# A change to a kernel

A Trainium2 kernel in Tile. Each change is traced through the code before it is run; then its result is given, and at the end why.

## The inputs

From the reference program:

~~~python
D_MODEL = 1024
BATCH = 1
SEQ = 2048
DEPTH = 1
D_MIX = D_MODEL
HEAD_DIM = 64
ATT_WIDTH = D_MIX // 2
N_Q_HEADS = ATT_WIDTH // HEAD_DIM
N_KV_HEADS = 2
Q_WIDTH = N_Q_HEADS * HEAD_DIM
KV_WIDTH = N_KV_HEADS * HEAD_DIM
HY_WIDTH = D_MIX - ATT_WIDTH
HY_ORDER = 2
IN_PROJ_WIDTH = Q_WIDTH + 2 * KV_WIDTH + (HY_ORDER + 1) * HY_WIDTH
D_FF = 4 * D_MODEL
GRID_W = 64
Q_BLOCK = 128
ROPE_THETA = 10000.0
SHORT_CONV = 3
FILTER_EMB = 33
FILTER_HIDDEN = 64
N_DIRS = 2
N_FILT = HY_ORDER * N_DIRS * HY_WIDTH
SHORT_DECAY_PCT = 0.3
LONG_DECAY_PCT = 1.5
DECAY_TARGET = 1e-2
EPS = 1e-6
kernel_name = 'hymba_attn_hyena_encoder'
~~~

The reference program's inputs, by name, type and shape:

~~~text
x: float32 [1, 2048, 1024]
norm1_g: float32 [1, 1024]
w_in: float32 [1, 1024, 2304]
q_norm_g: float32 [1, 64]
k_norm_g: float32 [1, 64]
hy_conv_w: float32 [1, 3, 1536]
hy_conv_b: float32 [1, 1536]
filt_w1: float32 [1, 33, 64]
filt_b1: float32 [1, 64]
filt_w2: float32 [1, 64, 64]
filt_b2: float32 [1, 64]
filt_w3: float32 [1, 64, 64]
filt_b3: float32 [1, 64]
filt_w4: float32 [1, 64, 2048]
filt_freq: float32 [1, 64]
filt_deltas: float32 [1, 2048]
hy_skip_d: float32 [1, 2, 512]
attn_out_g: float32 [1, 512]
hy_out_g: float32 [1, 512]
w_out: float32 [1, 1024, 1024]
norm2_g: float32 [1, 1024]
w_mlp_in: float32 [1, 1024, 4096]
w_mlp_out: float32 [1, 4096, 1024]
final_g: float32 [1024]
~~~

## The kernel

This version passes the check below. Parts that the changes do not touch are left out, as marked.

~~~python
import math
from contextlib import ExitStack
from itertools import chain, islice
import numpy as np
import concourse.bass as bass
import concourse.tile as tile
from concourse import mybir
from concourse.masks import make_identity
F32 = mybir.dt.float32
F32R = mybir.dt.float32r
I32 = mybir.dt.int32
AF = mybir.ActivationFunctionType
# ... lines 13 to 16 left out
P = 128
SEQ = 2048
DM = 1024
NT = SEQ // P
ND = DM // P
HD = 64
NQ = 8
NKV = 2
G = NQ // NKV
QW = NQ * HD
HYW = 512
DFF = 4096
NF = DFF // 256
EPS = 1e-6
RSQRT_BITS = float(0x5F3759DF)
def f32(ap):
    return ap.bitcast(F32)
class Ctx:
    pass
def setup(tc, ctx, a):
# ... lines 37 to 39 left out
    k.cpool = ctx.enter_context(tc.tile_pool(name="cpool", bufs=1))
    k.dram = ctx.enter_context(tc.tile_pool(name="dram", bufs=1, space=DRAM))
# ... lines 42 to 46 left out
    k.cw = k.cpool.tile([P, 3, 12], F32, name="cw")
    k.cb = k.cpool.tile([P, 12], F32, name="cb")
# ... lines 49 to 54 left out
    k.aT_d = k.dram.tile([2, DM, SEQ], F32, name="aT_d")
# ... lines 56 to 62 left out
    k.uw_d = k.dram.tile([3 * HYW // P, P, 2, ND, P], F32, name="uw_d")
# ... lines 64 to 66 left out
    k.u_d = k.dram.tile([3 * HYW, SEQ], F32, name="u_d")
    return k
def aligned(pool, n):
    pool.tile([P, n // 4], F32, name="gap", bufs=1)
def sbuf(k, name, bufs=1, **kw):
    return k.tc.tile_pool(name=name, bufs=bufs, reuse_waits="tile", **kw)
class Banks:
    def __init__(self, k, name, single, double=()):
        self.bufs = {**dict(single), **dict(double)}
# ... lines 76 to 83 left out
    def get(self, tag, name, dtype=F32):
        shape = [P, 2, 512] if tag in self.double else [P, 512]
        return self.pool.tile(shape, dtype, name=name, tag=tag, bufs=self.bufs[tag])
def rstd_steps(k, pool, ssq, n, width, name, got):
# ... lines 88 to 91 left out
    nc.vector.tensor_scalar(out=y[:], in0=ssq, scalar1=1.0 / n, scalar2=EPS, op0=ALU.mult, op1=ALU.add)
# ... lines 93 to 97 left out
    nc.vector.scalar_tensor_tensor(out=e[:], in0=e[:], scalar=-0.5, in1=y[:], op0=ALU.mult, op1=ALU.mult)
    nc.vector.scalar_tensor_tensor(out=r[:], in0=e[:], scalar=1.5, in1=r[:], op0=ALU.add, op1=ALU.mult)
    got.append(r)
def rstd_from_root(*args):
    got = []
    pump(rstd_steps(*args, got), 3)
    return got[0]
def spaced(gen, n):
    for i, _ in enumerate(gen):
# ... lines 107 to 109 left out
def mixed(a, na, b, nb):
    while True:
        for gen, n, other in ((a, na, b), (b, nb, a)):
            for _ in range(n):
                if next(gen, "done") == "done":
# ... lines 115 to 120 left out
def pump(gen, n=1):
    for _ in range(n):
        if gen is None or next(gen, "done") == "done":
            return
def mm3(k, out, l_hi, l_lo, r_hi, r_lo, start, stop):
    mm = k.nc.tensor.matmul
    mm(out, l_hi, r_hi, start=start, stop=False)
    mm(out, l_hi, r_lo, start=False, stop=False)
    return mm(out, l_lo, r_hi, start=False, stop=stop)
def small_tables(k):
    nc, a = k.nc, k.a
    nc.gpsimd.dma_start(out=k.cw[:], in_=a["hy_conv_w"][0].rearrange("w (c p) -> p w c", p=P),
                        allow_slow_non_contiguous=True)
    nc.gpsimd.dma_start(out=k.cb[:], in_=a["hy_conv_b"][0].rearrange("(c p) -> p c", p=P),
                        allow_slow_non_contiguous=True)
    nc.gpsimd.dma_start(out=k.dl[:], in_=a["filt_deltas"][0].rearrange("(c p) -> p c", p=P),
# ... lines 137 to 143 stand in the diff
    root = pa.tile([P, 1], F32, name="root", bufs=1)
    nc.vector.memset(root[:], 1.0)
    nc.scalar.activation(out=root[:], in_=root[:], func=AF.Sqrt)
    k.g1 = k.cpool.tile([P, ND], F32, name="g1")
    nc.scalar.dma_start(out=k.g1[:], in_=a["norm1_g"][0].rearrange("(d p) -> p d", p=P),
                        allow_slow_non_contiguous=True)
    unit = pa.tile([P, HD], F32, name="unit", bufs=1)
    nc.gpsimd.memset(unit[:], 0.0)
    nc.gpsimd.memset(unit[:, 0:1], 1.0)
    W = QW + 2 * NKV * HD
    NH = NQ + NKV
    pw_pool = sbuf(k, "pw")
    pw = pw_pool.__enter__()
# ... lines 157 to 186 stand in the diff
            for d in range(4):
                nc.tensor.transpose(tp[:, d * P:(d + 1) * P], src[:, (d0 + d) * P:(d0 + d + 1) * P], k.ident[:])
            tps.append(tp[:].rearrange("p (d t) -> p d t", t=P))
        for i, c in enumerate(tps):
            nc.scalar.copy(out=hi[:, 4 * i:4 * i + 4], in_=c)
        aT[t] = hi, lo, tps
    def turned_low(t):
# ... lines 194 to 201 stand in the diff
        o = ps.get("qk", "qkv")
        for d in range(ND):
            mm3(k, o[:, :cw], hi[:, d], lo[:, d], wh[:, d, c0:c0 + cw], wl[:, d, c0:c0 + cw], d == 0, d == ND - 1)
        return o
    def heads(o, n):
        return o[:, :n * HD].rearrange("p (h e) -> p h e", e=HD)
    def taken(t, o, i):
        if i == 0:
            y[t] = pa.tile([P, NH, HD], F32, name="y", bufs=2)
            z[t] = pa.tile([P, NH, HD], F32, name="z", bufs=1)
            cs[t] = pa.tile([P, 2, HD], F32, name="cs", bufs=2)
            nc.sync.dma_start(out=cs[t][:], in_=a["rope"][t * P:(t + 1) * P])
        s, n = (slice(0, NQ), NQ) if i == 0 else (slice(NQ, NH), NKV)
        nc.scalar.copy(out=y[t][:, s], in_=heads(o, n))
        nc.scalar.activation(out=z[t][:, s], in_=heads(o, n), func=AF.Square)
        nc.gpsimd.tensor_mul(out=y[t][:, s], in0=y[t][:, s], in1=qkg[:, i:i + 1].to_broadcast([P, n, HD]))
        if i:
            v = pa.tile([P, NKV, HD], F32, name="v")
            nc.scalar.copy(out=v[:], in_=o[:, P:2 * P].rearrange("p (h e) -> p h e", e=HD))
            nc.sync.dma_start(out=k.v_d[t], in_=v[:])
            w[t] = pa.tile([P, NH, HD], F32, name="w", bufs=1)
            nc.gpsimd.tensor_mul(out=w[t][:], in0=y[t][:], in1=cs[t][:, 0:1].to_broadcast([P, NH, HD]))
    def rotation(t):
        ss, got = pa.tile([P, NH], F32, name="ss"), []
        nc.vector.tensor_reduce(out=ss[:], in_=z[t][:], axis=AX.X, op=ALU.add)
        steps = rstd_steps(k, pa, ss[:], HD, NH, "qr", got)
        next(steps)
        yield
        next(steps)
# ... lines 231 to 233 left out
        for ax in range(2):
            nc.vector.tensor_mul(out=zv[:, :, ax], in0=yv[:, :, ax, ::-1],
                                 in1=sv[:, ax].unsqueeze(1).to_broadcast([P, NH, 2, 16]))
        pump(steps)
        nc.vector.tensor_add(out=w[t][:], in0=w[t][:], in1=z.pop(t)[:])
        yield
        nc.vector.tensor_mul(out=w[t][:], in0=w[t][:], in1=got[0][:].unsqueeze(2).to_broadcast([P, NH, HD]))
        yield
        hl[t] = pa.tile([P, NH, 2, HD], F32R, name="hl", bufs=2)
        nc.scalar.copy(out=hl[t][:, :, 0], in_=w[t][:])
        yield
        nc.vector.tensor_sub(out=hl[t][:, :, 1], in0=w[t][:], in1=f32(hl[t][:, :, 0]))
        kk[t] = pa.tile([P, NKV, 2, 2, HD], F32R, name="kk", bufs=2)
        nc.gpsimd.tensor_copy(out=kk[t][:, :, :, 0], in_=f32(hl[t][:, NQ:]))
        nc.gpsimd.tensor_copy(out=kk[t][:, :, 0, 1], in_=f32(hl[t][:, NQ:, 0]))
        nc.gpsimd.tensor_copy(out=kk[t][:, :, 1, 1], in_=unit[:].unsqueeze(1).to_broadcast([P, NKV, HD]))
        for x in (y, w, cs):
            del x[t]
    def turn(t, g):
        tq[g] = ps.get("tq", "tq", F32R)
# ... lines 254 to 256 left out
    def stored(t, g):
        qs = pa.tile([P, 4, P], F32R, name="qs", bufs=3)
        nc.scalar.copy(out=qs[:], in_=f32(tq.pop(g)[:]).rearrange("p (h t) -> p h t", t=P))
        ts = slice(t * P, (t + 1) * P)
        if g < 2:
            dst = k.q_d[4 * g:4 * g + 4, :, ts].rearrange("h p t -> p h t")
        else:
            dst = k.k_d[:, :, :, ts].rearrange("h a p t -> p (h a) t")
        nc.sync.dma_start(out=dst, in_=f32(qs[:]))
# ... lines 266 to 298 stand in the diff
            stored(i - 2, 0)
        if own:
            oq = project(i, *q_cols)
# ... lines 302 to 332 stand in the diff
            taken(i, oq, 0)
        if mine:
            stored(i - 2, 2)
        if own:
            okv[i] = project(i, *kv_cols)
# ... lines 338 to 366 stand in the diff
                if d in UW_VEC:
# ... lines 368 to 430 stand in the diff
        t = pool.tile([P, 512], F32R, name="kt", bufs=bufs)
        k.nc.sync.dma_start(out=f32(t[:]), in_=k.k_d[kv, part, :, b * 512:(b + 1) * 512])
        c.append(t)
    return c
def load_q(k, n):
    kv, t = n // NT, n % NT
    q = k.early.tile([P, G, P], F32R, name="q", bufs=3)
    q2 = k.early.tile([P, G, P], F32R, name="q2", bufs=3)
    src = k.q_d[kv * G:(kv + 1) * G, :, t * P:(t + 1) * P].rearrange("h p t -> p h t")
    k.nc.sync.dma_start(out=f32(q[:]), in_=src)
    k.nc.sync.dma_start(out=f32(q2[:HD]), in_=src[:HD])
    return q, q2
def load_v(k, pool, half):
    v = pool.tile([P, NT // 2, NKV, HD], F32, name="vt", bufs=1)
    t0 = half * NT // 2
    k.nc.sync.dma_start(out=v[:], in_=k.v_d[t0:t0 + NT // 2].rearrange("t p h e -> p t h e"))
    return v
def attention(k, a1, ps, side):
    nc = k.nc
    fold = a1.tile([P, 96], F32, name="fold", bufs=1)[:, :HD + 1]
    nc.vector.memset(fold, 0.0)
    nc.vector.tensor_copy(out=fold[:HD, :HD], in_=k.ident[:HD, :HD])
    nc.vector.memset(fold[HD:, HD:], 1.0)
# ... lines 454 to 457 left out
    def peak(u, i):
        b, h = i // G, i % G
        s = ps.get("sc", "sc")
# ... lines 461 to 463 left out
        k.mark_v = nc.vector.tensor_reduce(out=u.top[:, h, b:b + 1], in_=s[:], axis=AX.X, op=ALU.max, negate=True)
        if i == 15:
            low = a1.tile([P, 16], F32, name="low", bufs=2)[:, :G]
            nc.vector.tensor_reduce(out=low, in_=u.top[:], axis=AX.X, op=ALU.min)
            u.diag = a1.tile([P, G, P], F32R, name="diag", bufs=2)
            nc.vector.tensor_mul(out=u.diag[:], in0=k.ident[:].unsqueeze(1).to_broadcast([P, G, P]),
                                 in1=low.unsqueeze(2).to_broadcast([P, G, P]))
    def shift(u):
        s = ps.get("sc", "sh")
        nc.tensor.matmul(s[:], ones[:], u.diag[:].rearrange("p h t -> p (h t)"), start=True, stop=True)
        nc.scalar.copy(out=u.q2[HD:], in_=s[HD:].rearrange("p (h t) -> p h t", t=P))
    def weights(u, j):
        s = ps.get("st", "st")
        b, c = j // 4, slice(j % 4 * P, (j % 4 + 1) * P)
        hi, lo = kt[u.kv, b]
        nc.tensor.matmul(s[:], lo[:, c], u.q2[:].rearrange("p h t -> p (h t)"), start=True, stop=False)
        nc.tensor.matmul(s[:], hi[:, c], u.q[:].rearrange("p h t -> p (h t)"), start=False, stop=True)
# ... lines 481 to 503 left out
    def finish(u):
# ... lines 505 to 511 left out
        nc.vector.tensor_mul(out=ao[:], in0=fv[:, :, :HD], in1=r.unsqueeze(2).to_broadcast([P, G, HD]))
        nc.sync.dma_start(out=k.att_d[u.t * P:(u.t + 1) * P, u.kv * 256:(u.kv + 1) * 256],
                          in_=ao[:].rearrange("p h e -> p (h e)"))
    def begin(n):
        u = Ctx()
        u.kv, u.t = n // NT, n % NT
        u.q, u.q2 = qs.pop(n)
        if n + 1 < NKV * NT:
            qs[n + 1] = load_q(k, n + 1)
        if n == 0:
            vt.append(load_v(k, a1, 1))
# ... lines 523 to 532 left out
    for step in range(-AHEAD, total + FIN + 1):
        if 0 <= step < total:
            hold.append(weights(units[step // 16], step % 16))
# ... lines 536 to 538 left out
        if i < total:
            if i % 16 == 0:
                units.append(begin(i // 16))
# ... lines 542 to 545 left out
        pump(side, int(due))
# ... lines 547 to 554 left out
            finish(done)
            done = None
    if done:
        finish(done)
    pump(side, 10 ** 6)
LAG, RUN = 2, 8
AHEAD = 22
SH = 2
# ... lines 563 to 569 stand in the diff
NOP = 8
NRAW = 4
def mix_weights(k, pool, part):
    nc, a = k.nc, k.a
    wo, raws = [], []
    for c in range(4):
        r0 = (4 * part + c) * P
        raw = pool.tile([P, DM], F32, name="oraw", tag="raw", bufs=NRAW)
        (nc.scalar if part else nc.sync).dma_start(out=raw[:], in_=a["w_out"][0, r0:r0 + P, :])
        raws.append(raw)
    yield
    for c, raw in enumerate(raws):
        g = k.go[:, 4 * part + c:4 * part + c + 1]
        hi, lo = (k.wa.tile([P, DM], F32R, name="wo", tag="op", bufs=NOP) for _ in range(2))
        nc.scalar.mul(out=hi[:], in_=raw[:], mul=g)
        nc.vector.scalar_tensor_tensor(out=lo[:], in0=raw[:], scalar=g, in1=f32(hi[:]),
                                       op0=ALU.mult, op1=ALU.subtract)
        wo.append((hi, lo))
        yield wo
def mix_setup(k, pool):
# ... lines 590 to 597 left out
    aligned(k.wa, 32)
    k.n2 = k.wa.tile([P, HYW // 8], F32, name="n2")
    src = k.n2_d.rearrange("(g c) -> c g", c=8)
    for c in range(8):
        nc.scalar.dma_start(out=k.n2[c * NT:(c + 1) * NT], in_=src[c:c + 1].to_broadcast([NT, HYW // 8]),
                            allow_slow_non_contiguous=True)
    k.weights = mix_weights(k, pool, 0)
    next(k.weights)
def operand_parts(k, src):
    hi = k.wa.tile([P, 4, P], F32R, name="oh", bufs=2)
    lo = k.wa.tile([P, 4, P], F32R, name="ol", bufs=2)
    k.nc.scalar.copy(out=hi[:], in_=src)
    k.nc.vector.tensor_sub(out=lo[:], in0=src, in1=f32(hi[:]))
    return hi, lo
def att_operands(k, ps, t, got):
# ... lines 613 to 618 left out
    ssq = k.wa.tile([P, 16], F32, name="assq", bufs=2)[:, :1]
    nc.scalar.activation(out=sq[:].rearrange("p c t -> p (c t)"), in_=ax[:], func=AF.Square, accum_out=ssq)
# ... lines 621 to 626 left out
def hy_load(k, n, t):
    first = n < 2
    parts = []
# ... lines 630 to 676 left out
def mix(k, mo, pool, top, ps, wo, mlp):
# ... lines 678 to 683 left out
    tiles = [8 * half + 4 * s + i for half, i, s in order]
# ... lines 685 to 690 left out
        u.parts = hy_load(k, n, u.t)
# ... lines 692 to 703 left out
    def squared(u):
        nc.scalar.activation(out=u.m[:], in_=u.h[:], func=AF.Square, scale=DM ** -0.5, accum_out=u.ssq[:])
    def room(u):
        own = u.n == NT - 1
        u.m = (pool if own else mo).tile([P, DM], F32, name="m", tag="h" if own else "raw", bufs=3 if own else NRAW)
        u.ssq = pool.tile([P, 1], F32, name="r2s", bufs=2)
# ... lines 710 to 719 left out
        nc.scalar.mul(out=u.m[:, 512:], in_=u.h[:, 512:], mul=r[:])
    def turned(u):
        u.tp = ps.get("x", "mt")
        for c in range(2):
            for d in range(4):
                nc.tensor.transpose(u.tp[:, c, d * P:(d + 1) * P], u.m[:, (4 * c + d) * P:(4 * c + d + 1) * P],
                                    k.ident[:])
# ... lines 727 to 754 left out
        for _ in range(min(n, len(sums))):
            sums.pop(0)()
    def cast(n):
        for _ in range(min(n, len(splits))):
# ... lines 759 to 761 left out
    def rest():
        while casts:
            j, i = casts.pop(0)
            hi, lo = k.mh[j][:, i], k.ml[j][:, i]
# ... lines 766 to 823 left out
def mlp_in(k, mo, ps):
    nc, a = k.nc, k.a
    NB = 2 * DFF // 256
    raws, sums, ops, blk, held = {}, {}, {}, {}, {}
    def load(n):
        raws[n] = []
        for i in range(2):
            raw = mo.tile([P, ND, P], F32, name="w1raw", tag="raw", bufs=NRAW)
# ... lines 832 to 851 left out
        nc.scalar.copy(out=op[:, 0], in_=sums[n][p])
# ... lines 853 to 856 left out
    def right(p):
        j = M_SLOT[p]
        nc.sync.dma_start(out=f32(k.ml[j][:]), in_=k.mo_d[j])
        nc.scalar.copy(out=k.mh[j][:], in_=f32(k.ml[j][:]))
        nc.vector.tensor_sub(out=k.ml[j][:], in0=f32(k.ml[j][:]), in1=f32(k.mh[j][:]))
    def tile(name, bufs):
        return held.pop(name, None) or k.mi.tile([P, 512], F32, name=name, bufs=bufs)
    def extra(name, tag, bufs):
        return k.wa.tile([P, 512], F32, name=name, tag=tag, bufs=bufs)
    def add(x, u, name="r", bufs=4, t=None):
# ... lines 867 to 888 left out
    early = []
# ... lines 890 to 903 left out
    held.update((name, tile(name, bufs)) for name, bufs in (("sn", 2), ("u2", 1), ("u4", 1), ("r", 4)))
# ... lines 905 to 913 left out
            b.p1 = tile("sn", 2)
# ... lines 915 to 947 left out
def mlp_out(k, pool, ps):
# ... lines 949 to 955 left out
    held = {"o": [pool.tile([P, DM], F32, name="o", bufs=4)], "wr": [], "ah": [], "x": [], "bh": [], "ar": []}
    def get(name, shape, bufs, dtype=F32):
        if held[name]:
            return held[name].pop()
        return pool.tile(shape, dtype, name=name, bufs=bufs)
    def raw_w():
        return get("wr", [P, 512], WRB)
# ... lines 963 to 971 left out
        held[name] = [new()]
    for t in range(8):
        hs[1, t] = pool.tile([P, DM], F32, name="hs1", bufs=8)
    x1, x2, hraw, wraw, hops, wops, last = {}, {}, {}, {}, {}, {}, {}
    def load_w(t, r, c, f, queue=nc.sync):
        queue.dma_start(out=t[:], in_=w_out[r, f, :, c * 512:(c + 1) * 512])
        return t
    def load(i):
# ... lines 980 to 982 left out
        if p == 3:
            t0, kh = f // 2, f % 2
# ... lines 985 to 998 left out
    def split_w(out, src):
        nc.scalar.copy(out=out[0], in_=src)
        nc.vector.tensor_sub(out=out[1], in0=src, in1=f32(out[0]))
    def prepare(i):
        p, f = steps[i]
        raw = hraw.pop(i)
# ... lines 1005 to 1030 left out
        if p == 5:
            x, = last[f]
            last[f] = [pool.tile([P, 512], F32R, name="x", bufs=2 * NF)[:] for part in range(2)]
# ... lines 1034 to 1037 left out
    def done(p, t, y):
        def add(engine, s, c, x):
            h = hs[s, t][:, c * 512:(c + 1) * 512]
            engine.tensor_add(out=h, in0=x[:], in1=h)
        if p == 1:
            if t % 2 == 0:
                pair = get("o", [P, DM], 4)
                u[t], u[t + 1] = pair[:, :512], pair[:, 512:]
            nc.scalar.copy(out=u[t][:], in_=y[:])
            add(nc.gpsimd, 0, 0, u[t])
        elif p in (6, 7):
            nc.vector.tensor_add(out=u[t][:], in0=y[:], in1=u[t][:])
            add(nc.gpsimd, p - 6, 1, u[t])
            if p == 7:
                add(nc.gpsimd, 1, 0, u[t])
        else:
            for s, c in {4: [(1, 0)], 2: [(0, 0)], 5: [(1, 1), (0, 1)], 3: [(0, 1)]}[p]:
                add(nc.vector, s, c, y)
    def final(s, t):
        h = hs[s, t]
        o = get("o", [P, DM], 4)
        ssq = pool.tile([P, 1], F32, name="fs", bufs=2)
        nc.scalar.activation(out=o[:], in_=h[:], func=AF.Square, accum_out=ssq[:])
        r = rstd_from_root(k, pool, ssq[:], DM, 1, "rf")
        nc.vector.scalar_tensor_tensor(out=o[:], in0=h[:], scalar=r[:], in1=k.gf[:], op0=ALU.mult, op1=ALU.mult)
        r0 = t // 4 * DM + s * 512 + t % 4 * P
# ... lines 1064 to 1068 left out
    for i, (p, f) in enumerate(steps):
        if i == 8:
            nc.sync.dma_start(out=k.gf[:], in_=a["final_g"].unsqueeze(0).to_broadcast([P, DM]))
# ... lines 1072 to 1077 left out
        if f == 0:
            y = [ps.get("y", "y") for t in range(8)]
        h = hops.pop(i)
        for j in range(8):
            lhs = [h[:, part, j * P:(j + 1) * P] for part in range(2)]
            if p == 3:
                t, kb = f // 2, f % 2 * 8 + j
                mm3(k, y[t][:], *lhs, *last[kb], kb == 0, kb == NF - 1)
            else:
                mm3(k, y[j][:], *lhs, *wops[i], f == 0, f == NF - 1)
            if p != 3 and f == NF - 1:
                done(p, j, y[j])
        if p == 3 and f % 2:
            done(p, f // 2, y[f // 2])
            final(0, f // 2)
# ... lines 1093 to 1161 stand in the diff
        if p0 == 0:
            nc.gpsimd.tensor_copy(out=k.hc[:, 1, 0:1], in_=f32(k.hc[:, 0, 0:1]))
        yield
def filter_taps(k, f1, ps):
    nc, a = k.nc, k.a
    w4h = f1.tile([P, 4, HYW], F32R, name="w4h")
    w4l = f1.tile([P, 4, HYW], F32R, name="w4l")
    for c in range(4):
        w4 = f1.tile([P, HYW], F32, name="w4", tag="taps", bufs=3)
        for i in range(2):
            nc.scalar.dma_start(out=w4[i * FH:(i + 1) * FH], in_=a["filt_w4"][0, :, c * HYW:(c + 1) * HYW])
        nc.scalar.copy(out=w4h[:, c], in_=w4[:])
        nc.vector.tensor_sub(out=w4l[:, c], in0=w4[:], in1=f32(w4h[:, c]))
    dl, skip = k.dl, k.skip
    dn = f1.tile([P, 16], F32, name="dn")
    nc.vector.tensor_scalar_mul(out=dn[:], in0=dl[:], scalar1=-1.0)
    nc.vector.tensor_tensor(out=dn[:], in0=dn[:], in1=dl[:], op=ALU.min)
    ab = f1.tile([P, 2, 4, 8], F32, name="ab")
    first = f1.tile([P, 2, 4], F32, name="first")
    for b in range(4):
        s = slice(b * 512, (b + 1) * 512)
        for i in range(2):
            tr = f1.tile([P, 512], F32, name="tr", bufs=2)
            nc.sync.dma_start(out=tr[:], in_=a["trow"][i:i + 1, s].to_broadcast([P, 512]))
            for o in range(2):
                for ct in range(4):
                    ci = o * 8 + i * 4 + ct
                    cs = slice(ct * P, (ct + 1) * P)
                    ex = f1.tile([P, 512], F32, name="ex", bufs=2)
                    nc.scalar.activation(out=ex[:], in_=tr[:], func=AF.Exp, scale=dn[:, ci:ci + 1])
                    d = ps.get("u", "ft")
                    for part, w in enumerate((w4h, w4l)):
                        nc.tensor.matmul(d[:], w[:, o * 2 + i, cs], k.hc[:, i, s], start=part == 0, stop=part == 1)
                    tp = f1.tile([P, 512], F32, name="taps", bufs=3)
# ... lines 1196 to 1198 left out
                    if i == 0 and b == 0:
                        nc.vector.tensor_copy(out=first[:, o, ct:ct + 1], in_=tp[:, 0:1])
                    nc.sync.dma_start(out=k.taps_d[o, cs, i * SEQ + b * 512:i * SEQ + (b + 1) * 512], in_=tp[:])
                    nc.scalar.activation(out=ex[:], in_=tp[:], func=AF.Abs,
                                         accum_out=ab[:, o, ct, 4 * i + b:4 * i + b + 1])
                    yield
    total = f1.tile([P, 2, 4], F32, name="total")
    nc.vector.tensor_reduce(out=total[:], in_=ab[:], axis=AX.X, op=ALU.add)
    nc.vector.tensor_mul(out=skip[:], in0=skip[:], in1=total[:])
    nc.vector.tensor_add(out=first[:], in0=first[:], in1=skip[:])
    for o in range(2):
        nc.sync.dma_start(out=k.taps_d[o, :, 0:1].rearrange("(c p) t -> p c t", p=P), in_=first[:, o].unsqueeze(2),
# ... lines 1211 to 1219 left out
class Tables:
# ... lines 1221 to 1224 left out
        for _ in EDGES:
            self.ahead()
    def ahead(self):
# ... lines 1228 to 1239 left out
class Feed:
    def __init__(self, k, name, table, src, engines, bufs, wait=0, fold=True):
# ... lines 1242 to 1276 left out
    def get(self):
        self.fill()
        self.used += 1
        return self.e.pop(0)
    def close(self):
        self.pool.__exit__(None, None, None)
def unload(k, A, s, n):
# ... lines 1284 to 1287 left out
    copy, scale = ((nc.scalar.copy, nc.scalar.mul), (nc.vector.tensor_copy, nc.vector.tensor_scalar_mul))[n % 2]
# ... lines 1289 to 1307 left out
    for _ in range(3):
        yield
    for _ in range(FEED_F[1] - 1):
# ... lines 1311 to 1313 left out
def filter_dft(k, g1, ps, side):
    nc, a = k.nc, k.a
    A = g1.tile([P, P, P], F32, name="A")[:]
# ... lines 1317 to 1365 left out
def conv(k, o, c1, ps, side):
# ... lines 1367 to 1371 left out
    A = c1.tile([P, P, P], F32, name="A")[:]
# ... lines 1373 to 1397 left out
        nc.scalar.copy(out=Af[:, f], in_=s[:].rearrange("p (g c) -> p g c", c=4))
# ... lines 1399 to 1426 left out
    def turned(gb):
        b = c1.tile([P, 2, 512], F32, name="b", bufs=2)
        for half in range(2):
            tp = ps.get("s", "bt")
            for g in range(4):
                nc.tensor.transpose(tp[:, g * P:(g + 1) * P], A[:, (4 * gb + g) * 2 + half], k.ident[:])
            nc.scalar.copy(out=b[:, half], in_=tp[:])
        return b[:].rearrange("p h (g q m) -> p h q g m", q=2, m=HF)
# ... lines 1435 to 1443 left out
    def parts(gb, z, z2, hl):
# ... lines 1445 to 1455 left out
    for gb in range(16):
# ... lines 1457 to 1464 left out
        pair = ps.get("x", "yo")
# ... lines 1466 to 1472 left out
        nc.scalar.copy(out=odd, in_=yo[:, 1])
# ... lines 1474 to 1491 left out
    pair = ps.get("x", "yo")
# ... lines 1493 to 1514 left out
def dft_tables():
# ... lines 1516 to 1537 left out
    ang = 2.0 * np.pi * (k1 + 32 * k2) / 4096.0
    at = (np.arange(HF) - 63.5)[:, None]
    turns = np.zeros((2, 15, P, P))
    edges = np.zeros((2, 2, P, 2, P))
    for f in range(17):
        cs, sn = np.cos(at * ang[f]), np.sin(at * ang[f])
        if f in EDGES:
            i = f // 16
            edges[0, i, :HF, 0], edges[0, i, HF:, 1] = cs, (-sn if i else sn)
            edges[1, i, :, 0, :HF], edges[1, i, :, 1, HF:] = cs.T, sn.T
        else:
            turns[0, f - 1] = np.concatenate([cs, sn])
# ... lines 1550 to 1554 left out
def rope_table():
    row = np.repeat(np.arange(SEQ // 64, dtype=np.float32), 64)
    col = np.tile(np.arange(64, dtype=np.float32), SEQ // 64)
    half = HD // 2
    inv = np.float32(10000.0) ** (-np.arange(0, half, 2, dtype=np.float32) / np.float32(half))
    inv = inv.astype(np.float32)
    t = np.zeros((SEQ, 2, HD), np.float32)
    for i, pos in enumerate((row, col)):
# ... lines 1563 to 1570 left out
def constants():
    z, t = filter_features()
    return {"rope": rope_table(), "zT": z, "trow": t, **dft_tables()}
INPUTS = ["x", "norm1_g", "w_in", "q_norm_g", "k_norm_g", "hy_conv_w", "hy_conv_b", "filt_w1", "filt_b1",
          "filt_w2", "filt_b2", "filt_w3", "filt_b3", "filt_w4", "filt_freq", "filt_deltas", "hy_skip_d",
          "attn_out_g", "hy_out_g", "w_out", "norm2_g", "w_mlp_in", "w_mlp_out", "final_g"]
def encoder_layer(tc, a):
    with ExitStack() as ctx:
        k = setup(tc, ctx, a)
# ... lines 1580 to 1590 stand in the diff
                    with Banks(k, "ps2", {"st": 2, "sc": 3, "o": 1, "u": 2}) as k.ps:
                        taps = taps_ahead(k, k.ps)
                        attention(k, at, k.ps, chain(islice(spaced(taps, 1), 16), mixed(taps, MA, k.u, MB)))
                k.up.__exit__(None, None, None)
        with sbuf(k, "wa") as k.wa:
            with Banks(k, "ps3", {"s": 4}, {"x": 2}) as ps:
                with sbuf(k, "hp") as hp:
                    side = att_part(k, hp, ps, list(range(NT)))
                    with sbuf(k, "fd") as fd:
                        mix_setup(k, fd)
                        with in_order(tc):
                            filter_dft(k, fd, ps, side)
                    with sbuf(k, "cv") as cv, in_order(tc):
                        conv(k, 0, cv, ps, side)
                        conv(k, 1, cv, ps, side)
                with sbuf(k, "mo") as mo:
                    mlp = mlp_in(k, mo, ps)
                    with sbuf(k, "mx") as mx, sbuf(k, "mt", side="right") as mt, in_order(tc):
                        mix(k, mo, mx, mt, ps, k.wo1, mlp)
                    with sbuf(k, "mi") as k.mi:
                        pump(mlp)
        with sbuf(k, "out") as out, Banks(k, "ps5", {"y": 8}) as ps:
            mlp_out(k, out, ps)
def kernel(**inputs):
# ... lines 1615 to 1623 left out
    a["out"] = nc.dram_tensor("out", (1, SEQ, DM), F32, kind="ExternalOutput").ap()
# ... lines 1625 to 1628 left out
~~~

## The check

Each version is built for the chip and then run in the instruction-level simulator with its race detector on. The run must end, and the outputs must be finite and agree with the reference within bounds. A version can fail by a data race, a semaphore race, a deadlock, NaN or inf, wrong values, a read of memory that it has not written, or a refusal by the build. The simulator fills memory that was never written with NaN and refuses most reads of bytes that still belong to an earlier tile. Tile gives a tile its slot at its first write; tiles of one tag take their slots in the order in which the code first writes them, while other ready work may be reordered; a deadlock over slots is found when the kernel is built.

## Change 1, to the kernel above

~~~diff
--- before.py
+++ after.py
@@ -137,7 +137,6 @@
                         allow_slow_non_contiguous=True)
     nc.gpsimd.dma_start(out=k.skip[:], in_=a["hy_skip_d"][0].rearrange("o (c p) -> p o c", p=P),
                         allow_slow_non_contiguous=True)
-    nc.vector.tensor_scalar_mul(out=k.qkg[:, 0], in0=k.qkg[:, 0], scalar1=HD ** -0.5)
 def qkv_proj(k, pa, ps, side, u):
     nc, a = k.nc, k.a
     x, w_in = a["x"][0], a["w_in"][0]
@@ -157,30 +156,36 @@
     wh = pw.tile([P, ND, W], F32R, name="wh", bufs=1)
     wl = pw.tile([P, ND, W], F32R, name="wl", bufs=1)
     qkg = pa.tile([P, 2, HD], F32, name="qkg", bufs=1)
-    raws = {}
     def load_w(d, c0, c1):
-        raws[d, c0] = pw.tile([P, c1 - c0], F32, name=f"wraw{c0}", bufs=4 if c0 else 3)
-        nc.sync.dma_start(out=raws[d, c0][:], in_=w_in[d * P:(d + 1) * P, c0:c1])
+        nc.sync.dma_start(out=f32(wl[:, d, c0:c1]), in_=w_in[d * P:(d + 1) * P, c0:c1])
     def split_w(d, c0, c1):
-        raw = raws.pop((d, c0))
-        nc.scalar.mul(out=wh[:, d, c0:c1], in_=raw[:], mul=k.g1[:, d:d + 1])
-        nc.vector.scalar_tensor_tensor(out=wl[:, d, c0:c1], in0=raw[:], scalar=k.g1[:, d:d + 1],
+        raw = f32(wl[:, d, c0:c1])
+        nc.scalar.mul(out=wh[:, d, c0:c1], in_=raw, mul=k.g1[:, d:d + 1])
+        nc.vector.scalar_tensor_tensor(out=wl[:, d, c0:c1], in0=raw, scalar=k.g1[:, d:d + 1],
                                        in1=f32(wh[:, d, c0:c1]), op0=ALU.mult, op1=ALU.subtract)
+    ring = k.uf.tile([P, 4, DM], F32, name="xt", tag="X")
     def load_x(t):
-        xt[t] = pw.tile([P, DM], F32, name="xt", bufs=3)
-        nc.sync.dma_start(out=xt[t][:], in_=x[t * P:(t + 1) * P, :])
+        xt[t] = ring[:, t % 4]
+        nc.sync.dma_start(out=xt[t], in_=x[t * P:(t + 1) * P, :])
     def squared(t):
         xs[t] = pa.tile([P, DM], F32, name="xs", bufs=3)
         ssq = pa.tile([P, 1], F32, name="ssq")
-        nc.scalar.activation(out=xs[t][:], in_=xt[t][:], func=AF.Square, accum_out=ssq[:])
+        nc.scalar.activation(out=xs[t][:], in_=xt[t], func=AF.Square, accum_out=ssq[:])
         rs[t] = []
         return rstd_steps(k, pa, ssq[:], DM, 1, "rstd", rs[t])
     def scaled(t):
         r, = rs.pop(t)
-        nc.scalar.mul(out=xs[t][:], in_=xt.pop(t)[:], mul=r[:])
+        nc.scalar.mul(out=xs[t][:], in_=xt.pop(t), mul=r[:])
+        if t + 4 < NT:
+            load_x(t + 4)
     def turned(t):
-        hi = pa.tile([P, ND, P], F32R, name="ah", bufs=2)
-        lo = pa.tile([P, ND, P], F32R, name="al", bufs=2)
+        if t < NT - QT:
+            hi, lo = (pa.tile([P, ND, P], F32R, name=n, bufs=2)[:] for n in ("ah", "al"))
+        else:
+            if t == NT - QT:
+                k.A = k.uf.tile([P, ND, 2, QT * P], F32R, name="A", tag="A")
+            c0 = (t - NT + QT) * P
+            hi, lo = (k.A[:, :, i, c0:c0 + P] for i in range(2))
         tps, src = [], xs.pop(t)
         for d0 in range(0, ND, 4):
             tp = ps.get("tp", "tp")
@@ -194,8 +199,8 @@
         hi, lo, tps = aT[t]
         for i, c in enumerate(tps):
             nc.vector.tensor_sub(out=lo[:, 4 * i:4 * i + 4], in0=c, in1=f32(hi[:, 4 * i:4 * i + 4]))
-        for i, part in enumerate((hi, lo)):
-            nc.sync.dma_start(out=k.aT_d[i, :, t * P:(t + 1) * P].rearrange("(d p) t -> p d t", p=P), in_=f32(part[:]))
+        for i, part in enumerate((hi, lo) if t < NT - QT else ()):
+            nc.sync.dma_start(out=k.aT_d[i, :, t * P:(t + 1) * P].rearrange("(d p) t -> p d t", p=P), in_=f32(part))
     def project(t, c0, c1):
         hi, lo, _ = aT[t]
         cw = c1 - c0
@@ -266,33 +271,42 @@
     xt, xs, rs, aT, y, z, w, cs, hl, kk, tq, okv = ({} for _ in range(12))
     q_cols, kv_cols = (0, QW), (QW, W)
     load_x(0)
-    for d in range(4):
+    pump(side)
+    for d in range(ND):
         load_w(d, *q_cols)
     load_x(1)
-    for d in range(4, ND):
-        load_w(d, *q_cols)
-    for d in range(4):
+    for d in range(ND):
         load_w(d, *kv_cols)
     load_x(2)
-    for d in range(4, ND):
-        load_w(d, *kv_cols)
+    load_x(3)
     nc.gpsimd.dma_start(out=qkg[:, 0], in_=a["q_norm_g"].to_broadcast([P, HD]))
     nc.gpsimd.dma_start(out=qkg[:, 1], in_=a["k_norm_g"].to_broadcast([P, HD]))
-    k.qkg = qkg
     small_tables(k)
-    ahead = {-3: range(3), -2: range(3, 6), -1: range(6, ND)}
-    for i in range(-3, NT + 2):
+    pump(squared(0), 3)
+    for d in range(2):
+        split_w(d, *q_cols)
+    scaled(0)
+    for d in range(2, 4):
+        split_w(d, *q_cols)
+    turned(0)
+    for d in range(4, 6):
+        split_w(d, *q_cols)
+    turned_low(0)
+    pump(squared(1), 3)
+    for d in range(6, ND):
+        split_w(d, *q_cols)
+    scaled(1)
+    pump(squared(2), 3)
+    for i in range(NT + 2):
         norms = rot = iter(())
-        own, mine = 0 <= i < NT, 0 <= i - 2 < NT
+        own, mine = i < NT, 0 <= i - 2 < NT
         tail = i >= NT
-        if 2 < i + 5 < NT:
-            load_x(i + 5)
         if i == NT - 3:
             k.first = load_q(k, 0), {(0, b): load_k(k, k.early, 0, b, 4) for b in range(2)}, load_v(k, k.early, 0)
         if mine:
             turn(i - 2, 0)
         if tail:
-            pump(u, 2)
+            pump(u, 3)
         if 0 <= i - 1 < NT:
             taken(i - 1, okv.pop(i - 1), 1)
         if mine:
@@ -302,31 +316,30 @@
         if 0 <= i - 1 < NT:
             rot = rotation(i - 1)
             next(rot)
-        if 0 <= i + 2 < NT:
+        if i == 0:
+            for d in range(ND):
+                split_w(d, *kv_cols)
+            nc.vector.tensor_scalar_mul(out=qkg[:, 0], in0=qkg[:, 0], scalar1=HD ** -0.5)
+        if i + 2 < NT:
             scaled(i + 2)
         pump(rot)
-        if 0 <= i + 3 < NT:
+        if i + 3 < NT:
             norms = squared(i + 3)
             pump(norms, 2)
         pump(rot)
         pump(norms)
-        for d in ahead.get(i, ()):
-            split_w(d, *q_cols)
         if mine:
             turn(i - 2, 1)
         if tail:
-            pump(u, 2)
+            pump(u, 3)
         pump(rot)
         if mine:
             stored(i - 2, 1)
-        if 0 <= i + 1 < NT:
+        if i + 1 < NT:
             turned(i + 1)
         pump(rot)
-        if 0 <= i + 1 < NT:
+        if i + 1 < NT:
             turned_low(i + 1)
-        if i == 0:
-            for d in range(ND):
-                split_w(d, *kv_cols)
         if mine:
             turn(i - 2, 2)
         if own:
@@ -338,29 +351,29 @@
             del aT[i]
         if i > 0:
             pump(side)
-        pump(u, {NT - 5: 1, NT - 4: 3, NT - 3: 3, NT - 2: 3}.get(i, 0))
+        pump(u, {NT - 6: 1, NT - 5: 3, NT - 4: 3, NT - 3: 4, NT - 2: 4, NT - 1: 5, NT: 10}.get(i, 0))
         if i == NT - 1:
             pw_pool.__exit__(None, None, None)
-            pump(u)
     pump(side, 10 ** 6)
+    aligned(pa, 96)
 def u_proj(k):
     nc, a = k.nc, k.a
     w_in = a["w_in"][0]
     nct = 3 * HYW // P
-    H, NB = 512, 4
+    H, NB = QT * P, NT // QT
     cw, cb = k.cw, k.cb
+    uws = [k.uf.tile([P, 2, ND, P], F32R, name="uw0")[:]]
     def load_a(b, d):
-        t = pu.tile([P, 2, H], F32R, name="aT", bufs=ND)
-        nc.sync.dma_start(out=f32(t[:]), in_=k.aT_d[:, d * P:(d + 1) * P, b * H:(b + 1) * H].rearrange("a p t -> p a t"))
-        return t
-    def load_w(b, ct):
-        w = uws[(b * nct + ct) % 2]
-        if b:
-            nc.sync.dma_start(out=f32(w[:]), in_=k.uw_d[ct])
-            return w, iter(())
-        c0 = 768 + ct * P
-        raw = raws[ct % 2]
-        nc.sync.dma_start(out=raw[:], in_=w_in[:, c0:c0 + P].rearrange("(d p) c -> p d c", p=P))
+        nc.sync.dma_start(out=f32(k.A[:, d]),
+                          in_=k.aT_d[:, d * P:(d + 1) * P, b * H:(b + 1) * H].rearrange("a p t -> p a t"))
+    def load_w(n):
+        w = uws[n % 3]
+        if n >= nct:
+            nc.sync.dma_start(out=f32(w), in_=k.uw_d[n % nct])
+            return iter(())
+        raw = f32(w[:, 1])
+        c0 = 768 + n * P
+        nc.sync.dma_start(out=raw, in_=w_in[:, c0:c0 + P].rearrange("(d p) c -> p d c", p=P))
         def split():
             for d in range(ND):
                 nc.scalar.mul(out=w[:, 0, d], in_=raw[:, d], mul=k.g1[:, d:d + 1])
@@ -368,63 +381,62 @@
                     nc.vector.scalar_tensor_tensor(out=w[:, 1, d], in0=raw[:, d], scalar=k.g1[:, d:d + 1],
                                                    in1=f32(w[:, 0, d]), op0=ALU.mult, op1=ALU.subtract)
                 else:
-                    nc.gpsimd.tensor_mul(out=raw[:, d], in0=raw[:, d], in1=k.g1[:, d:d + 1].to_broadcast([P, P]))
-                    nc.gpsimd.tensor_sub(out=w[:, 1, d], in0=raw[:, d], in1=f32(w[:, 0, d]))
+                    t = k.uf.tile([P, P], F32, name="uwg", bufs=1)
+                    nc.gpsimd.tensor_mul(out=t[:], in0=raw[:, d], in1=k.g1[:, d:d + 1].to_broadcast([P, P]))
+                    nc.gpsimd.tensor_sub(out=w[:, 1, d], in0=t[:], in1=f32(w[:, 0, d]))
                 yield
-            nc.sync.dma_start(out=k.uw_d[ct], in_=f32(w[:]))
+            nc.sync.dma_start(out=k.uw_d[n], in_=f32(w))
             yield
-        return w, split()
-    uws, raws = [k.uf.tile([P, 2, ND, P], F32R, name="uw0")], [k.uf.tile([P, ND, P], F32, name="uraw0")]
-    nw, rest = load_w(0, 0)
+        return split()
+    rest = {0: load_w(0)}
     yield
-    for _ in rest:
+    for _ in rest[0]:
+        yield
+    pair = k.uf.tile([P, 2, 2, ND, P], F32R, name="uw12", tag="X")
+    uws += [pair[:, 0], pair[:, 1]]
+    rest[1], rest[2] = load_w(1), load_w(2)
+    yield
+    for _ in rest[1]:
         yield
     k.up = sbuf(k, "up")
     pu = k.up.__enter__()
-    aT = [load_a(0, d) for d in range(ND)]
-    uws.append(pu.tile([P, 2, ND, P], F32R, name="uw1", bufs=1))
-    raws.append(pu.tile([P, ND, P], F32, name="uraw1", bufs=1))
     edge = pu.tile([P, nct, 2], F32, name="edge", bufs=1)
-    aligned(pu, 160)
-    yield
-    for b in range(NB):
-        last = b == NB - 1
-        for ct in range(nct):
-            w = nw
-            wh, wl = w[:, 0], w[:, 1]
-            if b * nct + ct + 1 < NB * nct:
-                nw, rest = load_w(*divmod(b * nct + ct + 1, nct))
-            u = pu.tile([P, H + 3], F32, name="u", bufs=2)
-            lead = 2 if b else 1
-            if b:
-                nc.vector.tensor_copy(out=u[:, 0:2], in_=edge[:, ct])
-            else:
-                nc.vector.memset(u[:, 0:1], 0.0)
-            if last:
-                nc.vector.memset(u[:, H + 2:H + 3], 0.0)
-            o = k.ps.get(k.u_tag, "uo")
-            for d in range(ND):
-                mm3(k, o[:], wh[:, d], wl[:, d], aT[d][:, 0], aT[d][:, 1], d == 0, d == ND - 1)
-                if ct == nct - 1 and not last:
-                    aT[d] = load_a(b + 1, d)
-                if not k.calm:
-                    pump(rest)
-                yield
-            nc.scalar.copy(out=u[:, lead:lead + H], in_=o[:])
-            pump(rest, 10)
+    for n in range(NB * nct):
+        b, ct = NB - 1 - n // nct, n % nct
+        w = uws[n % 3]
+        if 0 < n < NB * nct - 2:
+            rest[n + 2] = load_w(n + 2)
+        split = rest.pop(n + 1, iter(()))
+        u = pu.tile([P, H + 3], F32, name="u", bufs=2)
+        lead = 0 if b else 1
+        if not b:
+            nc.vector.memset(u[:, 0:1], 0.0)
+        if b == NB - 1:
+            nc.vector.memset(u[:, H:H + 1], 0.0)
+        else:
+            nc.vector.tensor_copy(out=u[:, lead + H:lead + H + 2], in_=edge[:, ct])
+        o = k.ps.get(k.u_tag, "uo")
+        for d in range(ND):
+            mm3(k, o[:], w[:, 0, d], w[:, 1, d], k.A[:, d, 0], k.A[:, d, 1], d == 0, d == ND - 1)
+            if ct == nct - 1 and b:
+                load_a(b - 1, d)
+            pump(split)
             yield
-            if not last:
-                nc.vector.tensor_copy(out=edge[:, ct], in_=u[:, lead + H - 2:lead + H])
-            n = H + (b > 0) - (not last)
-            t0 = b * H - (b > 0)
-            y = pu.tile([P, H + 1], F32, name="uy", bufs=2)
-            nc.scalar.activation(out=y[:, :n], in_=u[:, 1:n + 1], func=AF.Identity,
-                                 bias=cb[:, ct:ct + 1], scale=cw[:, 1, ct:ct + 1])
-            yield
-            for tap in (0, 2):
-                nc.vector.scalar_tensor_tensor(out=y[:, :n], in0=u[:, tap:tap + n], scalar=cw[:, tap, ct:ct + 1],
-                                               in1=y[:, :n], op0=ALU.mult, op1=ALU.add)
-            nc.sync.dma_start(out=k.u_d[ct * P:(ct + 1) * P, t0:t0 + n], in_=y[:, :n])
+        nc.scalar.copy(out=u[:, lead:lead + H], in_=o[:])
+        pump(split, 10)
+        yield
+        if b:
+            nc.vector.tensor_copy(out=edge[:, ct], in_=u[:, lead:lead + 2])
+        m = H - (b == NB - 1) + (not b)
+        t0 = b * H + (b > 0)
+        y = pu.tile([P, H + 1], F32, name="uy", bufs=2)
+        nc.scalar.activation(out=y[:, :m], in_=u[:, 1:m + 1], func=AF.Identity,
+                             bias=cb[:, ct:ct + 1], scale=cw[:, 1, ct:ct + 1])
+        yield
+        for tap in (0, 2):
+            nc.vector.scalar_tensor_tensor(out=y[:, :m], in0=u[:, tap:tap + m], scalar=cw[:, tap, ct:ct + 1],
+                                           in1=y[:, :m], op0=ALU.mult, op1=ALU.add)
+        nc.sync.dma_start(out=k.u_d[ct * P:(ct + 1) * P, t0:t0 + m], in_=y[:, :m])
 def load_k(k, pool, kv, b, bufs):
     c = []
     for part in range(2):
@@ -563,7 +575,7 @@
 PB = 14
 RATE = 1.0
 MA, MB = 1, 6
-START = 30
+START = 28
 FIN = 3
 OSB = 2
 UW_VEC = 0, 1, 2, 3, 4, 5, 6, 7
@@ -1093,69 +1105,69 @@
             final(1, f // 2)
 OLOAD, OPREP = 3, 2
 WRB = 4
+QT = 4
 MAGIC = 1.5 * 2.0 ** 23
 TURN = 6.283185
-def sin_argument(k, pool, ps, bias, freq):
+def sin_argument(k, x, n, ps, bias, freq):
     nc = k.nc
-    x = pool.tile([P, 512], F32, name="sx", bufs=6)
-    n = pool.tile([P, 512], F32, name="sn", bufs=2)
-    nc.vector.tensor_scalar(out=x[:], in0=ps, scalar1=bias, scalar2=freq, op0=ALU.add, op1=ALU.mult)
-    nc.vector.tensor_scalar(out=n[:], in0=x[:], scalar1=MAGIC, scalar2=MAGIC, op0=ALU.add, op1=ALU.subtract)
-    nc.vector.tensor_sub(out=x[:], in0=x[:], in1=n[:])
+    nc.vector.tensor_scalar(out=x, in0=ps, scalar1=bias, scalar2=freq, op0=ALU.add, op1=ALU.mult)
+    nc.vector.tensor_scalar(out=n, in0=x, scalar1=MAGIC, scalar2=MAGIC, op0=ALU.add, op1=ALU.subtract)
+    nc.vector.tensor_sub(out=x, in0=x, in1=n)
     return x
 FH = 64
-def filter_hidden(k, f1, ps):
+def filter_hidden(k, ps):
     nc, a = k.nc, k.a
     H = FH
-    w1 = f1.tile([66, P], F32, name="w1")
-    w2 = f1.tile([P, P], F32, name="w2")
-    w3 = f1.tile([P, 2, P], F32, name="w3")
-    fb = f1.tile([P, 3], F32, name="fb")
-    fr = f1.tile([P, 1], F32, name="fr")
-    for t in (w1, w2, w3):
-        nc.gpsimd.memset(t[:], 0.0)
+    box = k.uf.tile([P, 16, 512], F32, name="box", tag="A")
+    sx, sn, zs = [box[:, i] for i in range(6)], [box[:, 6 + i] for i in range(2)], [box[:66, 8 + i] for i in range(2)]
+    w1, w2, w3 = box[:66, 10, :P], box[:, 10, P:2 * P], box[:, 10, 2 * P:].rearrange("p (i c) -> p i c", i=2)
+    fb, fr = box[:, 11, 0:3], box[:, 11, 3:4]
+    for b in range(2):
+        nc.gpsimd.dma_start(out=zs[b], in_=a["zT"][:, b * 512:(b + 1) * 512])
+    nc.gpsimd.memset(box[:, 10], 0.0)
     for i in range(2):
         h = slice(i * H, (i + 1) * H)
-        nc.gpsimd.dma_start(out=w1[33 * i:33 * (i + 1), h], in_=a["filt_w1"][0])
-        nc.gpsimd.dma_start(out=w2[h, h], in_=a["filt_w2"][0])
+        nc.gpsimd.dma_start(out=box[33 * i:33 * (i + 1), 10, h], in_=a["filt_w1"][0])
+        nc.gpsimd.dma_start(out=box[h, 10, P + i * H:P + (i + 1) * H], in_=a["filt_w2"][0])
         for j in range(2):
-            nc.gpsimd.dma_start(out=w3[h, i, j * H:(j + 1) * H], in_=a["filt_w3"][0])
+            c0 = (2 + i) * P + j * H
+            nc.gpsimd.dma_start(out=box[h, 10, c0:c0 + H], in_=a["filt_w3"][0])
         for j, b in enumerate(("filt_b1", "filt_b2", "filt_b3")):
-            nc.gpsimd.dma_start(out=fb[h, j:j + 1], in_=a[b][0].unsqueeze(1))
-        nc.gpsimd.dma_start(out=fr[h], in_=a["filt_freq"][0].unsqueeze(1))
-    nc.vector.tensor_scalar_mul(out=fr[:], in0=fr[:], scalar1=1.0 / (2.0 * math.pi))
+            nc.gpsimd.dma_start(out=box[h, 11, j:j + 1], in_=a[b][0].unsqueeze(1))
+        nc.gpsimd.dma_start(out=box[h, 11, 3:4], in_=a["filt_freq"][0].unsqueeze(1))
     yield
+    nc.vector.tensor_scalar_mul(out=fr, in0=fr, scalar1=1.0 / (2.0 * math.pi))
     def sines(args):
         for x in args:
-            nc.scalar.activation(out=x[:], in_=x[:], func=AF.Sin, scale=TURN)
+            nc.scalar.activation(out=x, in_=x, func=AF.Sin, scale=TURN)
         return args
+    count = iter(range(8))
     def argument(lhsT, rhs, bias):
         o = ps.get("fl", "fo")
         nc.tensor.matmul(o[:], lhsT, rhs, start=True, stop=True)
-        return sin_argument(k, f1, o[:], bias, fr[:])
+        n = next(count)
+        return sin_argument(k, sx[n % 6], sn[n % 2], o[:], bias, fr)
     args = []
     for b in range(2):
-        z = f1.tile([66, 512], F32, name="z", bufs=2)
-        nc.gpsimd.dma_start(out=z[:], in_=a["zT"][:, b * 512:(b + 1) * 512])
-        args.append(argument(w1[:], z[:], fb[:, 0:1]))
+        args.append(argument(w1, zs[b], fb[:, 0:1]))
         yield
     hid = sines(args)
     args = []
     for b in range(2):
-        args.append(argument(w2[:], hid[b][:], fb[:, 1:2]))
+        args.append(argument(w2, hid[b], fb[:, 1:2]))
         yield
     hid = sines(args)
     args = []
     for b in range(2):
         for i in range(2):
-            args.append(argument(w3[:, i], hid[b][:], fb[:, 2:3]))
+            args.append(argument(w3[:, i], hid[b], fb[:, 2:3]))
             yield
     sines(args)
     yield
     for n, h3 in enumerate(args):
         p0 = (n // 2 + n % 2 * 2) * 512
         s = slice(p0, p0 + 512)
-        nc.scalar.copy(out=k.hc[:, 0, s], in_=h3[:])
+        nc.scalar.copy(out=k.hc[:, 0, s], in_=h3)
         nc.vector.tensor_sub(out=k.hc[H:, 0, s], in0=h3[H:], in1=f32(k.hc[H:, 0, s]))
         src = f32(k.hc[:, 0, max(p0, 1):p0 + 512])[:, ::-1]
         nc.gpsimd.tensor_copy(out=k.hc[:, 1, SEQ - p0 - 511:SEQ - max(p0, 1) + 1], in_=src)
@@ -1580,11 +1592,10 @@
         with sbuf(k, "hid") as hid, sbuf(k, "early") as k.early:
             k.hc = hid.tile([P, 2, SEQ], F32R, name="hc")
             with sbuf(k, "uf") as k.uf:
-                k.u, k.u_tag, k.calm = u_proj(k), "qk", True
-                with sbuf(k, "p1", 2, side="right") as p1, sbuf(k, "f1", side="right") as f1:
+                k.u, k.u_tag = u_proj(k), "qk"
+                with sbuf(k, "p1", 2, side="right") as p1:
                     with Banks(k, "ps1", {"tp": 2, "qk": 3, "tq": 2, "fl": 1}) as k.ps, in_order(tc):
-                        qkv_proj(k, p1, k.ps, filter_hidden(k, f1, k.ps), k.u)
-                        k.calm = False
+                        qkv_proj(k, p1, k.ps, filter_hidden(k, k.ps), k.u)
                         pump(k.u, START)
                 k.u_tag = "u"
                 with sbuf(k, "at") as at:
~~~

### Trace

1. The diff in order.
 - `small_tables`: the qkg scaling leaves; it returns inside the loop at `i == 0`.
 - Weights: `wraw` tiles go, and the DMA lands in `wl`, which `split_w` then overwrites in place.
 - x: `ring` [P,4,DM], pool uf, tag "X", slot `t % 4`.
 - `turned`: the last QT=4 tiles write `k.A`, uf tag "A"; their `aT_d` stores go.
 - Prologue is unrolled, `side` is pumped once early, and the `u` pump counts change.
 - `u_proj`: blocks run 3 to 0, weights rotate `n % 3`, `pair` takes tag "X", `edge` runs backwards, and A is reloaded per d.
 - START becomes 28.
 - `filter_hidden`: every tile becomes a view of `box`, uf tag "A"; pool f1 in p1's scope goes.

2. In-place weights. DMA writes `wl[:, d, c0:c1]`; ACT reads `raw` and writes `wh`. DVE reads `raw` and `wh`, then writes `wl` at the same elements. Does ACT read after the overwrite? DVE needs `wh`, ACT's output, and Tile tracks that dependency. The DVE input and output are the same pattern with no shifted overlap, so the skill's overlap hazard of 2-port modes (Trainium skill, "VectorE: DVE Perf Modes") does not arise; there are also two tensor inputs. Every column is loaded: q 0..511 and kv 512..767 for all eight d.

3. x ring. Prologue loads x0..x3 into slots 0..3. `scaled(0)` reads slot 0 and then calls `load_x(4)`, into slot 0. Middle: i=5, `scaled(7)`, then `load_x(11)` into slot 3, after tile 7's two reads. Last: `scaled(11)` loads x15; `scaled(15)` at i=13 loads nothing. The square of tile t precedes `scaled(t)` in every case (t=2 in the prologue, t=3 at i=0). WAR edges hold the DMA behind the ACT reads.

4. qkg. Is the scaling ahead of its first reader? `taken(0, oq, 0)` runs late in i=0, and the scaling sits before `scaled(2)` in that trip. Its gpsimd DMA was issued in the prologue. The order is right.

5. Tag "X": ring is 4*1024*4 = 16 KiB, pair 2*2*8*128*4 = 16 KiB. When is `pair` first written? `u` pumps: i=10:1, 11:3, 12:3, 13:4, 14:4, 15:5. Pump 1 issues `load_w(0)`; pumps 2 to 10 take the nine yields of `split` (eight d and the store). Pump 11 creates `pair` and falls at the end of i=13. The ring's last reader, `scaled(15)`, is earlier in i=13, so the slot is free in program order. Pumps 12 to 20 finish `rest[1]`, with 20 at i=15. Pump 21 opens `up` at i=16, after `pw_pool.__exit__` at i=15. The count fits exactly.

6. u_proj rotation. n=0 uses slot 0; `0 < n` loads nothing, 1 and 2 being already requested. n=1: `load_w(3)` into slot 0, whose matmuls were n=0. Middle n=20: slot 2, load 22 into slot 1, last used by n=19. End: n=45 loads 47, and 46, 47 load none. `split = rest.pop(n + 1)` runs the split during the previous trip. `uw_d` chunks 0..11 are stored by splits before `load_w(12)` at n=10 reads chunk 0.

7. Block edges. b=3: lead 0, zero at u[512], m=511, t0=1537, so columns 1537..2047. b=2: edge at u[512:514], m=512, t0=1025, to 1536. b=1: 513..1024. b=0: lead 1, zero at u[0], edge at u[513:515], m=513, columns 0..512; tap 2 ends at u[514], the last of 515. Coverage is complete without overlap. `aT_d` holds only tiles 0..11, and the reloads ask for b = 2, 1, 0 only.

8. `box` contents. sx uses `n % 6`: stage one slots 0,1; stage two 2,3; stage three 4,5,0,1. Slots 0,1 are rewritten after stage two's matmuls read them; 2,3 stay intact. Weight rows are memset before the DMAs, fb and fr take both halves, and zs are 66 rows fully loaded. No unwritten read appears.

9. Tag "A": `box` is 16*512*4 = 32 KiB and `k.A` is 8*2*512*4 = 32 KiB, in a pool opened with bufs=1, hence one slot. Is `box` finished before `k.A` is first written? Yields of `filter_hidden`: loads 1; stage one 2; stage two 2; stage three 4; sines 1; the copies into `k.hc` 4. Total 14, and the last four each read an `h3` that is a view of `box`.

10. The pumps of `side`: one in the prologue, then one per trip for i > 0, at the end of the trip. Thus i=1 is pump 2, i=5 pump 6, i=10 pump 11. Pump 11 is the first hc copy (n=0). Pumps 12, 13, 14 come at the ends of i=11, 12, 13. All loop lines of `qkv_proj` are printed between the hunks and the kernel text, and none pumps `side` again there.

11. `k.A` is requested in `turned(12)`, since NT - QT = 12; `turned(i + 1)` makes that i=11. Its first write is `nc.scalar.copy(out=hi[:, 4 * i:4 * i + 4], in_=c)` in that call, before pump 12. So three copies out of `box` (`nc.scalar.copy(out=k.hc[:, 0, s], in_=h3)` and the DVE subtraction beside it) stand later in the code than the write that needs its slot.

12. Can those reads move ahead? The whole section runs under `in_order(tc)`, whose body is left out; its name and use indicate code order per engine. The `k.A` copy and the hc copies are both ACT instructions. The copy into `k.A` waits for the release of `box`, and that release depends on all accessors of `box`. Among them are ACT copies behind it in order. The Trainium skill ("PSUM — Partial Sum Buffer") gives ScalarE's queue as strict FIFO, so nothing passes the waiting copy once ordered. This is a cycle: `k.A` write, release of `box`, hc copy, ACT order, `k.A` write.

13. Would it turn up as overwritten data instead? Tile gives the slot at first write and only when the earlier tile is released, so the bytes are not taken while reads of `box` remain. The slot cycle is met when the kernel is built, before any value exists. Were `in_order` loose, the hc copies, which do not depend on `k.A`, could be scheduled earlier; that is the remaining route to a pass.

14. Weighing. In slots and order, the ring, pair, in-place split, edges and reloads all close. The tag "A" handover is off by three side pumps: `box` lives to i=13 while `k.A` begins at i=11. With code order kept on ACT this is certain on every schedule. The forecast is a slot deadlock found by the build.

Verdict before the run: it deadlocks (chance of passing: 9 in 100).

### Result

The version deadlocked.

~~~text
DeadlockException: Deadlock detected!
Tile uw12_2251 (needed by I-2252, InstDMACopy from kernel.py::376) is waiting for a slot of tag 'X' of pool 'uf' (bufs=1); all of that tag's slots are held by xt_121.
Tile q_3267 (needed by I-3269, InstDMACopy from kernel.py::452) is waiting for a slot of tag 'q' (without tag= or offset=, a tile's tag is its name) of pool 'early' (bufs=3); all of that tag's slots are held by q_2103, q_2855, q_3026.
Tile q2_3268 (needed by I-3270, InstDMACopy from kernel.py::453) is waiting for a slot of tag 'q2' (without tag= or offset=, a tile's tag is its name) of pool 'early' (bufs=3); all of that tag's slots are held by q2_2104, q2_2856, q2_3027.
Tile cs_2210 (needed by I-2211, InstDMACopy from kernel.py::218) is waiting for a slot of tag 'cs' (without tag= or offset=, a tile's tag is its name) of pool 'p1' (bufs=2); all of that tag's slots are held by cs_1914, cs_2061.
Tile A_1887 (needed by I-1898, InstTensorCopy from kernel.py::196) is waiting for a slot of tag 'A' (without tag= or offset=, a tile's tag is its name) of pool 'uf' (bufs=1); all of that tag's slots are held by box_123.
If the tiles on a line above must be live at the same time, raise bufs= for their tag or give some of them another tag.
  line 1636, in kernel: with tile.TileContext(nc) as tc:
~~~

## Why change 1 failed

Another version passed the same check. Against the failing version (the hunks that bear on the fault; 4 others are left out):

~~~diff
--- before.py
+++ after.py
@@ -350,8 +355,8 @@
             okv[i] = project(i, *kv_cols)
             del aT[i]
         if i > 0:
-            pump(side)
-        pump(u, {NT - 6: 1, NT - 5: 3, NT - 4: 3, NT - 3: 4, NT - 2: 4, NT - 1: 5, NT: 10}.get(i, 0))
+            pump(side, 1 if i < 8 else 2)
+        pump(u, {NT - 10: 1, NT - 9: 3, NT - 8: 3, NT - 7: 4, NT - 3: 1, NT - 2: 4, NT - 1: 5, NT: 10}.get(i, 0))
         if i == NT - 1:
             pw_pool.__exit__(None, None, None)
     pump(side, 10 ** 6)
@@ -362,51 +367,50 @@
     nct = 3 * HYW // P
     H, NB = QT * P, NT // QT
     cw, cb = k.cw, k.cb
-    uws = [k.uf.tile([P, 2, ND, P], F32R, name="uw0")[:]]
+    uws = [k.uf.tile([P, 2, ND, P], F32R, name="uw0", tag="U")[:]]
     def load_a(b, d):
         nc.sync.dma_start(out=f32(k.A[:, d]),
                           in_=k.aT_d[:, d * P:(d + 1) * P, b * H:(b + 1) * H].rearrange("a p t -> p a t"))
-    def load_w(n):
-        w = uws[n % 3]
-        if n >= nct:
-            nc.sync.dma_start(out=f32(w), in_=k.uw_d[n % nct])
-            return iter(())
-        raw = f32(w[:, 1])
+    def load_raw(n, raw):
         c0 = 768 + n * P
         nc.sync.dma_start(out=raw, in_=w_in[:, c0:c0 + P].rearrange("(d p) c -> p d c", p=P))
-        def split():
-            for d in range(ND):
-                nc.scalar.mul(out=w[:, 0, d], in_=raw[:, d], mul=k.g1[:, d:d + 1])
-                if d in UW_VEC:
-                    nc.vector.scalar_tensor_tensor(out=w[:, 1, d], in0=raw[:, d], scalar=k.g1[:, d:d + 1],
-                                                   in1=f32(w[:, 0, d]), op0=ALU.mult, op1=ALU.subtract)
-                else:
-                    t = k.uf.tile([P, P], F32, name="uwg", bufs=1)
-                    nc.gpsimd.tensor_mul(out=t[:], in0=raw[:, d], in1=k.g1[:, d:d + 1].to_broadcast([P, P]))
-                    nc.gpsimd.tensor_sub(out=w[:, 1, d], in0=t[:], in1=f32(w[:, 0, d]))
-                yield
-            nc.sync.dma_start(out=k.uw_d[n], in_=f32(w))
+        return raw
+    def split(n, raw):
+        w = uws[n and 2 - n % 2]
+        for d in range(ND):
+            nc.scalar.mul(out=w[:, 0, d], in_=raw[:, d], mul=k.g1[:, d:d + 1])
+            nc.vector.scalar_tensor_tensor(out=w[:, 1, d], in0=raw[:, d], scalar=k.g1[:, d:d + 1],
+                                           in1=f32(w[:, 0, d]), op0=ALU.mult, op1=ALU.subtract)
             yield
-        return split()
-    rest = {0: load_w(0)}
+        nc.sync.dma_start(out=k.uw_d[n], in_=f32(w))
+        yield
+    raws = {0: load_raw(0, k.box[:, 12:14].rearrange("p a (d c) -> p (a d) c", c=P))}
     yield
-    for _ in rest[0]:
+    for _ in split(0, raws[0]):
         yield
+    yield
     pair = k.uf.tile([P, 2, 2, ND, P], F32R, name="uw12", tag="X")
     uws += [pair[:, 0], pair[:, 1]]
-    rest[1], rest[2] = load_w(1), load_w(2)
+    for n in (1, 2):
+        raws[n] = load_raw(n, k.pa.tile([P, ND, P], F32, name="uraw", tag="xs", bufs=3)[:])
     yield
-    for _ in rest[1]:
+    for _ in split(1, raws[1]):
         yield
     k.up = sbuf(k, "up")
     pu = k.up.__enter__()
     edge = pu.tile([P, nct, 2], F32, name="edge", bufs=1)
     for n in range(NB * nct):
         b, ct = NB - 1 - n // nct, n % nct
-        w = uws[n % 3]
-        if 0 < n < NB * nct - 2:
-            rest[n + 2] = load_w(n + 2)
-        split = rest.pop(n + 1, iter(()))
+        w = uws[n and 2 - n % 2]
+        if n == 1:
+            ring = k.uf.tile([P, 2, ND, P], F32, name="uraw", tag="U")
+        if 0 < n < nct - 2:
+            raws[n + 2] = load_raw(n + 2, ring[:, n % 2])
+        parts = iter(())
+        if 0 < n < nct - 1:
+            parts = split(n + 1, raws[n + 1])
+        elif nct <= n + 1 < NB * nct:
+            nc.sync.dma_start(out=f32(uws[1 + n % 2]), in_=k.uw_d[(n + 1) % nct])
         u = pu.tile([P, H + 3], F32, name="u", bufs=2)
         lead = 0 if b else 1
         if not b:
~~~

The build stops on tag "A" of pool `uf`, one slot. `A_1887`, needed by `I-1898` (the `nc.scalar.copy(out=hi[...], in_=c)` of `turned`), waits for `box_123`. `turned(12)` runs in trip i=11 and makes the first write to `k.A`. `filter_hidden` has 14 yields. `side` is pumped once in the prologue and once at the end of each trip with i > 0, so only 11 are taken by the end of i=10. The last three groups of `nc.scalar.copy(out=k.hc[:, 0, s], in_=h3)` and the DVE subtraction, all reading `box`, come at the ends of i=11, 12 and 13. The release of `box` needs them; they stand behind the write waiting for that release.

The lines for `uw12_2251`, `q_3267`, `q2_3268` and `cs_2210` concern later instructions and are likely consequences; `scaled(14)` and `scaled(15)`, which still read `xt_121`, follow the stalled copy.

The rule is in the message (one slot, held by `box_123`) and in the stated slot rule; the body of `in_order` is left out.

The repair's `pump(side, 1 if i < 8 else 2)` gives 8 pumps by i=7, then 10, 12 and 14 by i=10. It also puts raw weights in `box`, so the `u` pumps move: 1+3+3+4 = 11 by i=9 finish `split(0, raws[0])`. All uses precede i=11, a cure.

On a chip. The build stops while the instructions are being ordered, so no program exists and nothing reaches a chip.

The trace in hindsight. The forecast was right. Steps 9 to 12 decided it: 14 yields, pumps 12 to 14 at i=11, 12 and 13, and `k.A` first written in `turned(12)` at i=11. The message names exactly that pair.

Step 6 is false in "`uw_d` chunks 0..11 are stored by splits before `load_w(12)` at n=10": chunk 11's split is pumped during n=10, after `load_w(12)` is issued. Only chunks 0..10 precede it; the load reads chunk 0.

Step 12 rested on the left-out body of `in_order`; the result settles that doubt, and step 13's route by early hc copies, against a pass.

To carry over. When two tiles are put under one tag with one slot and one is read by a generator pumped from a loop, count its yields against the pumps and check that its last read comes before the trip that first writes the other tile.
